# A change to a kernel

A Trainium2 kernel in raw Bass. Each change is traced through the code before it is run; then its result is given, and at the end why.

## The inputs

From the reference program:

~~~python
D_MODEL = 1024
BATCH = 1
SEQ = 2048
DEPTH = 1
D_MIX = D_MODEL
D_ATTN = D_MIX // 2
D_POOL = D_MIX - D_ATTN
HEAD_DIM = 64
N_Q_HEADS = D_ATTN // HEAD_DIM
N_KV_HEADS = 2
Q_PER_KV = N_Q_HEADS // N_KV_HEADS
D_KV = N_KV_HEADS * HEAD_DIM
WINDOW = 128
BLOCK = 128
N_BUCKETS = 32
MAX_DISTANCE = 128
POOL_WINDOWS = (2, 4, 8, 16)
N_POOL_GROUPS = len(POOL_WINDOWS)
POOL_GROUP = D_POOL // N_POOL_GROUPS
D_IN = 2 * D_ATTN + 2 * D_KV + 2 * D_POOL
EPS = 1e-6
NEG = -1e30
D_A = D_MODEL
D_B = D_MODEL
D_MIX_2 = D_A + D_B
N_GROUPS_A = 8
N_HEADS_B = 8
HEAD_DIM_B = D_B // N_HEADS_B
CHUNK = 128
SHORT_CONV = 3
FILTER_EMB = 33
FILTER_HIDDEN = 64
DECAY_TARGET = 1e-2
FAST_DECAY_PCT = 0.3
SLOW_DECAY_PCT = 1.5
D_IN_2 = 4 * D_A + 3 * D_B
_drawn_inputs = setup_inputs
def setup_inputs(seed=0):
    out = dict(first_inputs(seed))
    for name, value in second_inputs(seed + 1).items():
        if name != "x":
            out[name + "_2"] = value
    return out
def setup_inputs(seed=0):
    import zlib
    import numpy as np
    out = dict(_drawn_inputs(seed))
    spreads = {}
    factors = {'attn_sink': 8.0,
     'conv_b_2': 200.0,
     'filt_w1_2': 179.26,
     'filt_b1_2': 200.0,
     'filt_freq1_2': 200.0,
     'filt_w2_2': 168.854,
     'filt_b2_2': 200.0,
     'filt_freq2_2': 200.0,
     'filt_w3_2': 164.152,
     'filt_b3_2': 200.0,
     'filt_freq3_2': 200.0,
     'filt_w_out_2': 157.571,
     'sgu_norm_w_2': 11.095,
     'sgu_norm_b_2': 27.904,
     'sgu_b_2': 5.165,
     'conv_w_2': 2.972,
     'hyena_skip_2': 3.103}
    for name, (base, spread) in spreads.items():
        noise = np.random.default_rng([zlib.crc32(name.encode()), seed]).standard_normal(out[name].shape)
        drawn = base * np.exp(spread * noise) if base else spread * noise
        out[name] = __import__('jax').numpy.asarray(drawn.astype(out[name].dtype))
    for name, factor in factors.items():
        out[name] = (out[name] * factor).astype(out[name].dtype)
    return out
~~~

## The kernel

This version passes the check below. Parts that the changes do not touch are left out, as marked.

~~~python
import math
from contextlib import ExitStack
import concourse.bass as bass
import numpy as np
from concourse import mybir
F32 = mybir.dt.float32
F32R = mybir.dt.float32r
ALU = mybir.AluOpType
ACT = mybir.ActivationFunctionType
AX_X = mybir.AxisListType.X
P = 128
D = 1024
S = 2048
# ... lines 14 to 44 left out
HID = 64
def filter_row(eng, dst, src, rows, r, loaded):
    k, n = (0, 0) if r == 0 else ((r + 2) // 3, (r + 2) % 3)
    for half in range(2):
        row = bass.AP(src.tensor, (n * rows + k) * S + 1024 * half, [[0, HID], [1, 1024]])
        eng.dma_start(dst[HID * half:HID * half + HID], row).then_inc(loaded, 16)
def OPS_OF(rows):
    return 10 * rows - 9
def ROWS_OF(rows):
    return 3 * rows - 2
# ... lines 55 to 63 left out
def filter_op(v, link, W, q, acc, bufs, rows, row_in, row_used, first_rows_in=None):
# ... lines 65 to 67 left out
    def row(r):
# ... lines 69 to 74 left out
        return rows[r % 4]
# ... lines 76 to 104 left out
def first_block(nc, ctx, A, M, WOH, WOL, FH, FL, PS, kept, x1_d, h1_d, h2_d, wv_d):
    def sem(name):
        return ctx.enter_context(nc.semaphore(name))
# ... lines 108 to 111 left out
    def region(base, *dims):
        return region_of(M, base, *dims)
# ... lines 114 to 120 left out
    IDENT = region(48128, P)
# ... lines 122 to 149 left out
    WT = region(36643, HID)
# ... lines 151 to 252 left out
    def first_sync(sp, ahead_of_last, behind_mix, behind_stores):
        xt = A["x"].rearrange("o (i p) d -> p (o i) d", p=P)
        def tokens(c):
            chunk = slice(X_CHUNKS[c], X_CHUNKS[c + 1])
            sp.dma_start(X[:, chunk, :], xt[:, chunk, :]).then_inc(x_in[c], 16)
        tokens(0)
        for dst, name in ((RELT[0:32, :], "c_bucket"), (RELM[0:H, :], "c_relmask"), (RELB[0:32, :], "rel_bias")):
            sp.dma_start(dst, A[name]).then_inc(rel_in, 16)
        sp.dma_start(IDENT, A["c_ident"]).then_inc(norm_in, 16)
# ... lines 262 to 274 left out
        for half in range(2):
            p = slice(HID * half, HID * half + HID)
# ... lines 277 to 339 left out
        for half in range(2):
            p = slice(HID * half, HID * half + HID)
# ... lines 342 to 349 left out
        def rsqrt(dst, src, count, done, n=1):
# ... lines 351 to 365 left out
    def first_scalar(s, ahead_of_scale, ahead_of_square, behind_square):
        def scale_odd(i):
            s.wait_ge(rstd_done, i + 1)
            s.activation(X[:, i], X[:, i], ACT.Copy, scale=RS[:, i:i + 1]).then_inc(x_scaled[1], 1)
# ... lines 370 to 389 left out
        for j, (kind, g, _) in enumerate(turns1):
# ... lines 391 to 403 left out
            if kind == "u":
                if g:
                    s.wait_ge(pool_y, g)
                s.activation(PU[:, PAD:PAD + S], flat, ACT.Copy).then_inc(proj_evac, 1)
# ... lines 408 to 414 left out
            elif kind == "q":
                s.activation(Q[:, g], flat, ACT.Copy, scale=SCALE).then_inc(proj_evac, 1)
            elif kind == "k":
                s.activation(K[:, g], flat, ACT.Copy).then_inc(proj_evac, 1)
            elif kind == "v":
                s.activation(V.rearrange("p a b -> p (a b)"), flat, ACT.Copy).then_inc(proj_evac, 1)
# ... lines 421 to 426 left out
        def weights_high(k):
            s.activation(WOH[:, k], WOL[:, k].bitcast(F32), ACT.Copy).then_inc(woh_done, 1)
        def features_high(i):
# ... lines 430 to 433 left out
            s.activation(FH[:, i % 2, 0:4], GA[:, :, P * i:P * i + P], ACT.Copy).then_inc(fh_done, 1)
            s.activation(FH[:, i % 2, 4:8], FL[:, i % 2, 4:8].bitcast(F32), ACT.Copy).then_inc(fh_done, 1)
        for st, (n, g) in enumerate(STEPS):
            c0, c1 = cols_of(n)
            s.wait_ge(recip_done, st + 1)
            s.activation(SC[:, st % 3, 3, c0:c1], SC[:, st % 3, 3, c0:c1], ACT.Copy,
                         scale=SM[:, st % 3, 4, 3:4]).then_inc(last_prob_done, 1)
            for r in range(4):
# ... lines 442 to 445 left out
                s.activation(turned_keys(st % 2, r, nk), PS[:, 4 + r % 2, 0:nk], ACT.Copy).then_inc(pT_read, 1)
# ... lines 447 to 457 left out
        for i in range(NT):
# ... lines 459 to 475 left out
            s.activation(HS[:, i % 2], X1[:, i % 2], ACT.Copy, scale=RS2[:, i:i + 1]).then_inc(hs_done, 1)
# ... lines 477 to 484 left out
    def first_vector(v, ahead_of_last, behind_features):
# ... lines 486 to 513 left out
        for g, w in enumerate(POOL_WINDOWS):
# ... lines 515 to 531 left out
            for side, at in ((0, 0), (1, S - e)):
                link(v.tensor_tensor(PY[:, at:at + e], src[:, lo + at:lo + at + e], EDGE[:, g, e * side:e * side + e],
                                     ALU.mult))
                ins = v.tensor_tensor(PY[:, at:at + e], PY[:, at:at + e], PU[:, PAD + at:PAD + at + e], ALU.subtract)
                if side == 0:
# ... lines 537 to 644 left out
    def transposes(t, i, first, src, scaled, evac, done):
# ... lines 646 to 651 left out
        for k in range(KD):
            ins = t.transpose(PS[:, first + 2 * (i % 2) + k // 4, P * (k % 4):P * (k % 4) + P],
                              src[:, P * k:P * k + P], IDENT)
        ins.then_inc(done, 1)
    def first_tensor(t, ahead_of_turned):
# ... lines 657 to 729 left out
        def values(st):
# ... lines 731 to 734 left out
            def turned(r):
# ... lines 736 to 739 left out
                for x in range(len(ks)):
                    ins = t.transpose(PS[:, 4 + r % 2, P * x:P * x + P],
                                      SC[:, st % 3, r, c0 + P * x:c0 + P * x + P], IDENT)
# ... lines 743 to 811 left out
def parts_of(x, bits):
# ... lines 813 to 818 left out
    return out + [float(np.float32(x / SCALED))]
# ... lines 820 to 825 left out
def high_low(x):
    h = float(np.float32(x))
    return h, float(np.float32(x - h))
CH = 256
NCH = D // CH
# ... lines 831 to 833 left out
        def sem(name):
            return ctx.enter_context(nc.semaphore(name))
# ... lines 836 to 849 left out
def first_layer(v, link, x, vec, bufs, first, last):
# ... lines 851 to 883 left out
    def sine(x, n, r, rl, z, zl, zh2, zl2, odd, even, a, al, t1, t2, t3, t4):
        ts(n, x, float(np.float32(2 / math.pi)), MAGIC, MUL, ADD)
# ... lines 886 to 978 left out
def second_inputs(nc, A, PS, first, first_ctx, CC, HP, kept, h1_d, h2_d, vn_d, bi_d, u_d, gx_d, yb_d, wv_d):
    with ExitStack() as outer:
        def sem(name):
            return outer.enter_context(nc.semaphore(name))
# ... lines 983 to 997 left out
        def region(base, *dims):
            return region_of(MF, base, *dims)
# ... lines 1000 to 1006 left out
        W2 = region(8192, 3, HID)
        W3 = region(8384, HID)
        WT = region(8448, HID)
# ... lines 1010 to 1026 left out
        at = [0]
        def row_load(eng, r):
            if r >= 4:
                eng.wait_ge(row_used, r - 3)
            filter_row(eng, ROWS[r % 4], h1_d, HID, r, row_in[r % 4])
        def filter_work(v, n):
# ... lines 1033 to 1036 left out
            for _ in range(min(n, OPS_OF(HID) - at[0])):
                filter_op(v, link, W2, at[0], ACC, (TOT, BACK, MISS), ROWS, row_in, row_used)
                at[0] += 1
        def rows_behind(sp, a, n):
            for q in range(a, min(a + n, OPS_OF(HID))):
                r = row_used_by(q)
                if r is not None and r + 4 < ROWS_OF(HID):
                    row_load(sp, r + 4)
            return min(a + n, OPS_OF(HID))
# ... lines 1046 to 1060 left out
        with ExitStack() as ctx:
# ... lines 1062 to 1081 left out
            def values_sync(sp):
# ... lines 1083 to 1101 left out
                def behind_stores():
                    for i in (4, 5, 6, 7):
                        tokens(i)
                    for half in range(2):
                        p = slice(HID * half, HID * half + HID)
# ... lines 1107 to 1160 left out
            def values_scalar(s_, ahead_of_last):
                def values_high(c):
                    q = c % 4
                    high = WVH[:, 2 * q:2 * q + 2].rearrange("p k e -> p (k e)")
                    if c < 4:
                        s_.wait_ge(wv_in[q], 16)
                        s_.activation(high, WVL[:, 2 * q:2 * q + 2].rearrange("p k e -> p (k e)").bitcast(F32), ACT.Copy).then_inc(wh_done, 1)
                    else:
                        s_.wait_ge(wr_in[c % 2], 16 * ((c - 4) // 2 + 1))
                        s_.wait_ge(quarter_done, q + 1)
                        s_.activation(high, WR[:, c % 2], ACT.Copy).then_inc(wh_done, 1)
                def features_high(i):
# ... lines 1173 to 1180 left out
                    s_.activation(HX[:, high_at(i)], raw(i), ACT.Copy).then_inc(high_done, 1)
# ... lines 1182 to 1337 left out
        with ExitStack() as ctx:
# ... lines 1339 to 1374 left out
            def _(sp):
# ... lines 1376 to 1384 left out
                for d in range(2):
                    sp.dma_start(CC[HID * d:HID * d + HID, 0:CH], A["filt_w_out_2"][:, D * d:D * d + CH]).then_inc(kept.first_in, 16)
# ... lines 1387 to 1420 left out
            def _(s):
                def weights_high(w):
                    s.wait_ge(wr_in[w % 2], wr_count(w))
                    s.activation(WH[:, w % 2].rearrange("p k e -> p (k e)"), WR[:, w % 2], ACT.Copy).then_inc(wh_done, 1)
# ... lines 1425 to 1429 left out
                for j, (kind, n, _) in enumerate(tiles):
# ... lines 1431 to 1433 left out
                    if (kind, n) == ("hgate", 7):
                        s.wait_ge(arg3_done, 2)
                        s.activation(L3[2][0:HID], L3[1][0:HID], ACT.Sin).then_inc(sin3_done, 1)
                        s.activation(L3[2][HID:P, 1:S], L3[1][HID:P, S - 1:0:-1], ACT.Sin).then_inc(sin3_done, 1)
# ... lines 1438 to 1444 left out
                    elif kind == "third":
                        s.activation(L3[0], ps, ACT.Copy).then_inc(evac_done, 1)
# ... lines 1447 to 1452 left out
                    elif (kind, n) == LAST_TILE:
                        w = CW[:, 8 * CONV.index(kind) + n]
                        s.wait_ge(gx_stored, 16 * (n + 1))
                        for half in range(2):
                            s.wait_ge(last_half_done, half + 1)
                            part = slice(1024 * half, 1024 * half + 1024)
# ... lines 1459 to 1477 left out
            def _(v):
# ... lines 1479 to 1516 left out
                def third_angle(j):
# ... lines 1518 to 1522 left out
                    v.memset(L3[2][HID:P, 0:1], 0.0).then_inc(arg3_done, 1)
# ... lines 1524 to 1528 left out
                for j, (kind, n, _) in enumerate(tiles):
# ... lines 1530 to 1556 left out
                    if (kind, n) == ("x1", 6):
                        filter_work(v, OPS_OF(HID))
# ... lines 1559 to 1563 left out
            def _(t):
# ... lines 1565 to 1575 left out
                for j, (kind, n, _) in enumerate(tiles):
# ... lines 1577 to 1586 left out
                    elif kind == "third":
                        t.wait_ge(h2_done, 1)
                        for side in range(2):
                            for c in range(NTC):
                                p = slice(HID * (c // 2), HID * (c // 2) + HID)
                                ins = t.matmul(PS[HID * side:HID * side + HID, banks + c, :], W3[p],
                                               MISS[p, TC * (c % 2):TC * (c % 2) + TC], start=True, stop=True)
                    else:
                        w = slot_of[j]
                        t.wait_ge(wl_done, NV + w + 1)
                        for c in range(NTC):
# ... lines 1598 to 1604 left out
                            for k in range(KD):
                                wh, wl = WH[:, w % 2, k], WL[:, w % 2, k]
                                hh, hl = (HX[:, at:at + 4, k] for at in (high_at(4 * c), low_at(4 * c)))
# ... lines 1608 to 1617 left out
def reduce_angle(link, v, x, out, tmp):
    link(v.tensor_scalar(tmp, x, float(np.float32(0.5 / math.pi)), MAGIC, ALU.mult, ALU.add))
    link(v.tensor_scalar(tmp, tmp, MAGIC, None, ALU.subtract))
    for i, part in enumerate(TWO_PI):
        dst = out if i == len(TWO_PI) - 1 else x
        link(v.scalar_tensor_tensor(out=dst, in0=tmp, scalar=-part, in1=x, op0=ALU.mult, op1=ALU.add))
    two_pi = float(np.float32(2 * math.pi))
# ... lines 1625 to 1628 left out
def long_convolution(nc, A, CC, HP, KX, M, PS, kept, L, gx_d, u_d, ya_d, yb_d):
    with ExitStack() as ctx:
        def sem(name):
            return ctx.enter_context(nc.semaphore(name))
        def region(base, *dims):
            return region_of(M, base, *dims)
        STRIP = region(0, 32, P)
        INV = region(4096, 32, P)
        KS = region(8192, 3, 2, 512)
        KB = [region_of(KX, 0, 32 * CH), region(12288, 32 * CH)]
        UIN = region(20480, S)
        DEC = [region(22528 + 512 * i, 512) for i in range(4)]
        KABS = [region(11264 + 512 * i, 512) for i in range(2)]
        KSUM = region(24576, 512)
        WOC = [region_of(CC, 0, CH), region(25088, CH)]
        DELTA = region_of(CC, CH, CH)
        TNEG = region_of(CC, 2 * CH, 32)
        H3 = region_of(HP, 0, S)
        UB = region(25600, 32 * CH)
        GU = region(33792, S)
        UI = region(35840, S)
        GX = region(37888, 2, S // 2)
# ... lines 1651 to 1657 stand in the diff
        ONES = region(41548, 1)
        LAST = 2 * NCH - 1
        GX_LAST = region_of(HP, 0, 2, S // 2)
        YR, WR, GP = late_regions(KX)
        def by_bin(r):
            return r.rearrange("p (a c y) -> p a y c", a=16, y=2)
        def by_channel(r):
# ... lines 1665 to 1672 stand in the diff
            return GX_LAST[:, n % 2] if n // 2 == LAST else GX[:, n % 2]
        def ks_count(n):
            return 4 * n + 4 + n // 16 + 1
        def banks_of(n):
            return 2 * (n % 16 % 3), 2 * (n % 16 % 3) + 1
        def lag_of(cc):
            return 2 if cc == NCH - 1 else 1
        def sample_bank(kq):
            return 6 + kq % 2 if kq < 16 else 7
        const2_in = sem("c3b_in")
        fc_in = sem("fc_in")
        ones_set = sem("ones_set")
        rl_done = sem("rl_done")
        pm_done = sem("pm_done")
        chunk_in = [sem("chunk_in%d" % i) for i in range(2)]
        kgen_done = sem("kgen_done")
        decay_done = sem("decay_done")
        decay_in = [sem("decay_in%d" % i) for i in range(4)]
        k_weighted = sem("k_weighted")
        kabs_done = sem("kabs_done")
        kabs_added = sem("kabs_added")
        l1_done = sem("l1_done")
        l1_read = sem("l1_read")
# ... lines 1696 to 1702 stand in the diff
        kf_done = sem("kf_done")
        uf_done = sem("uf_done")
        ks_done = sem("ks_done")
        y_done = sem("y_done")
        inv_done = sem("inv_done")
        z_done = sem("z_done")
        it_done = sem("it_done")
        ia_done = sem("ia_done")
        yc_done = sem("yc_done")
        gu_in = sem("gu_in")
        gu_last_in = sem("gu_last_in")
        gx_in = [sem("gx_in%d" % i) for i in range(2)]
        gx_last_in = sem("gx_last_in")
        gx_used = sem("gx_used")
        skipped = sem("skipped")
        ya_done = sem("ya_done")
        ya_stored = kept.ya_stored
        block = ctx.enter_context(nc.Block())
        @block.sync
        def _(sp):
            def chunk_constants(cc):
                c0 = CH * cc
                if cc >= 2:
                    sp.wait_ge(k_weighted, 16 * (cc - 1))
                for d in range(2):
                    sp.dma_start(WOC[cc % 2][HID * d:HID * d + HID],
# ... lines 1729 to 1739 stand in the diff
            def gate_half(n):
                ug, half = n // 2, n % 2
                if ug == LAST:
                    sp.wait_ge(kgen_done, 16 * NCH)
                elif n >= 2:
                    sp.wait_ge(gx_used, n - 1)
                sp.dma_start(gate_part(n), gx_d[ug][:, 1024 * half:1024 * half + 1024]).then_inc(gx_last_in if ug == LAST else gx_in[half], 16)
            def gated_out(ug):
                sp.wait_ge(ya_done, ug + 1)
# ... lines 1749 to 1755 stand in the diff
            chunk_constants(1)
            channels_in(1)
            sp.wait_ge(kept.gx_stored, 128)
            for cc in range(NCH):
                gate_in(2 * cc)
                gate_half(4 * cc)
                gate_half(4 * cc + 1)
                if cc + 1 < NCH:
                    if cc + 2 < NCH:
                        chunk_constants(cc + 2)
                    channels_in(2 * cc + 2)
                    channels_in(2 * cc + 3)
                    gate_half(4 * cc + 2)
                    gated_out(2 * cc)
                    gate_in(2 * cc + 1)
                    gate_half(4 * cc + 3)
                    gated_out(2 * cc + 1)
            gate_in(LAST)
            gate_half(2 * LAST)
            gate_half(2 * LAST + 1)
            sp.wait_ge(ia_done, 4 * (LAST - 1))
# ... lines 1777 to 1787 left out
            gated_out(LAST - 1)
            gated_out(LAST)
# ... lines 1790 to 1792 left out
            sp.wait_ge(ya_stored[0], 16 * NCH)
        @block.gpsimd
        def _(g):
            for kq in range(16, 16 * NCH):
# ... lines 1797 to 1799 left out
        def _(s):
            def decays(kq):
                if kq == 0:
                    s.wait_ge(kept.first_in, 64)
                if kq >= 4:
                    s.wait_ge(k_weighted, kq - 3)
                for x in range(2):
                    s.activation(DEC[kq % 4][:, CH * x:CH * x + CH], DELTA, ACT.Exp,
                                 scale=TNEG[:, 2 * kq + x:2 * kq + x + 1]).then_inc(decay_done, 1)
            def absolute(kq):
                cc, j = kq // 16, kq % 16
                s.wait_ge(k_weighted, kq + 1)
                out = KB[cc % 2][:, 512 * j:512 * j + 512]
                if j == 0:
                    if cc:
                        s.wait_ge(l1_done, cc)
                    s.activation(KSUM, out, ACT.Abs).then_inc(kabs_done, 1)
                else:
# ... lines 1818 to 1831 stand in the diff
                else:
                    s.wait_ge(gu_in, 16 * (ug + 1))
                s.activation(gated(ug), gated(ug), ACT.Copy, scale=SKIP[:, ug:ug + 1]).then_inc(skipped, 1)
            def inverse_out(n):
                s.wait_ge(inv_done, n + 1)
                s.activation(UTB[:, n % 16], PS[:, 6, :].rearrange("p (y c) -> p y c", y=2), ACT.Copy).then_inc(z_done, 1)
            decays(0)
            for kq in range(16):
                if kq < 15:
# ... lines 1841 to 1848 stand in the diff
                    bank, ks = banks_of(n)[0], KS[:, p % 3]
                    s.wait_ge(kf_done, n + 1)
                    if n >= 3:
                        s.wait_ge(pm_done, n - 2)
                    for to in range(2):
                        s.activation(ks[HID * to:HID * to + HID, 0], PS[0:HID, bank, :], ACT.Copy).then_inc(ks_done, 1)
                    for to in range(2):
                        s.activation(ks[HID * to:HID * to + HID, 1], PS[HID:P, bank, :], ACT.Copy,
                                     scale=1.0 - 2.0 * to).then_inc(ks_done, 1)
                    if p == 0:
                        s.wait_ge(ks_done, ks_count(n) - 1)
                        s.activation(ks[0:1, 1, 0:CH], PS[HID:HID + 1, bank, 0:CH], ACT.Copy, scale=-1.0).then_inc(ks_done, 1)
                    if p >= lag_of(cc):
                        inverse_out(n - lag_of(cc))
                    if p:
                        if cc + 1 < NCH:
                            absolute(n + 15)
                        elif p in (12, 13):
                            s.wait_ge(au_done, 64)
                            features_high(s, kept, L, p - 12, 1)
                if cc + 1 == NCH:
                    s.wait_ge(uf_done, 64)
                    inverse_out(16 * cc + 14)
                    weights_high(s, kept, L, 0)
                    weights_high(s, kept, L, 1)
                    inverse_out(16 * cc + 15)
                    s.wait_ge(pm_done, 64)
                    weights_high(s, kept, L, 2)
                    skip(2 * cc)
                    weights_high(s, kept, L, 3)
                    skip(2 * cc + 1)
                    for n in range(4, W_EARLY):
                        weights_high(s, kept, L, n)
                    continue
                absolute(16 * cc + 31)
# ... lines 1884 to 1891 stand in the diff
            v.memset(ONES, 1.0).then_inc(ones_set, 1)
            def weighted(kq):
                cc, j = kq // 16, kq % 16
                v.wait_ge(kgen_done, kq + 1)
                if cc:
                    v.wait_ge(decay_in[kq % 4], 16 * ((kq - 16) // 4 + 1))
                else:
                    v.wait_ge(decay_done, 2 * kq + 2)
                if j == 0 and cc >= 2:
                    v.wait_ge(ia_done, 8 * (cc - 1))
                out = KB[cc % 2][:, 512 * j:512 * j + 512]
                v.tensor_tensor(out.rearrange("p (c x) -> p x c", x=2), PS[:, sample_bank(kq), :].rearrange("p (x c) -> p x c", x=2),
                                DEC[kq % 4].rearrange("p (x c) -> p x c", x=2), ALU.mult).then_inc(k_weighted, 1)
            def summed(kq):
                cc, j = kq // 16, kq % 16
                if j:
                    v.wait_ge(kabs_done, kq + 1)
                    if j > 1:
                        v.wait_ge(kabs_added, 15 * cc + j - 1)
                    v.tensor_tensor(KSUM, KSUM, KABS[j % 2], ALU.add).then_inc(kabs_added, 1)
            def filter_turned(cc, groups):
                for g in groups:
                    n = 16 * cc + g
                    if g == 0:
# ... lines 1916 to 1928 stand in the diff
                cc, ct = ug // 2, ug % 2
                v.wait_ge(z_done, 16 * cc + 16)
                for h in halves:
                    c = P * ct + 64 * h
                    v.transpose(KTC[cc % 2][:, c:c + 64], UTC[:, c:c + 64]).then_inc(it_done, 1)
            def norm(cc):
                v.wait_ge(l1_done, cc + 1)
                for ct in range(2):
                    v.tensor_scalar(RL[:, cc % 2, ct:ct + 1], PS[:, 6 + ct, 0:1], 1e-6, None, ALU.add).then_inc(l1_read, 1)
                v.wait_ge(l1_read, 2 * cc + 2)
                v.reciprocal(RL[:, cc % 2], RL[:, cc % 2]).then_inc(rl_done, 1)
            def gate(ug):
                cc = ug // 2
                v.wait_ge(rl_done, cc + 1)
                v.wait_ge(skipped, ug + 1)
                gu = gated(ug).rearrange("p (m i) -> p i m", i=32)
                for q in range(4):
                    v.wait_ge(ia_done, 4 * ug + q + 1)
                    v.scalar_tensor_tensor(out=gu[:, 8 * q:8 * q + 8], in0=PS[:, 4 + q, :].rearrange("p (i m) -> p i m", m=64),
                                           scalar=RL[:, cc % 2, ug % 2:ug % 2 + 1], in1=gu[:, 8 * q:8 * q + 8],
                                           op0=ALU.mult, op1=ALU.add).then_inc(yc_done, 1)
            def gate_product(ug):
                v.wait_ge(yc_done, 4 * ug + 4)
                for half in range(2):
                    if ug == LAST:
                        v.wait_ge(gx_last_in, 32)
                    else:
                        v.wait_ge(gx_in[half], 16 * (ug + 1))
                    part = gated(ug)[:, 1024 * half:1024 * half + 1024]
                    ins = v.tensor_tensor(part, part, gate_part(2 * ug + half), ALU.mult).then_inc(gx_used, 1)
                v.wait_ge(gx_used, 2 * ug + 2)
                v.sem_inc(ya_done, 1)
            for kq in range(16):
# ... lines 1962 to 1975 stand in the diff
                    u, ks = PS[:, banks_of(n)[1], :], KS[:, p % 3]
                    v.wait_ge(uf_done, n + 1)
                    v.wait_ge(ks_done, ks_count(n))
                    if n:
                        v.wait_ge(y_done, n)
                    v.tensor_tensor(PM[:, 0], u, ks[:, 0], ALU.mult)
                    v.tensor_tensor(PM[0:HID, 1], u[HID:P], ks[0:HID, 1], ALU.mult)
                    v.tensor_tensor(PM[HID:P, 1], u[0:HID], ks[HID:P, 1], ALU.mult).then_inc(pm_done, 1)
                    v.wait_ge(pm_done, n + 1)
                    v.tensor_tensor(UTB[:, p], PM[:, 0].rearrange("p (y c) -> p y c", y=2),
                                    PM[:, 1].rearrange("p (y c) -> p y c", y=2), ALU.subtract).then_inc(y_done, 1)
                    if cc + 1 < NCH:
# ... lines 1988 to 1993 stand in the diff
                    weights_low(v, kept, L, 0)
                    weights_low(v, kept, L, 1)
                    outputs_turned(2 * cc)
                    weights_low(v, kept, L, 2)
                    outputs_turned(2 * cc + 1)
                    weights_low(v, kept, L, 3)
                    gate(2 * cc)
                    gate_product(2 * cc)
                    gate(2 * cc + 1)
                    gate_product(2 * cc + 1)
                    for n in range(4, W_EARLY):
                        weights_low(v, kept, L, n)
                    continue
                if cc + 1 < NCH:
                    filter_turned(cc + 1, range(0, 1))
                    summed(16 * cc + 30)
                    filter_turned(cc + 1, range(1, 2))
                    summed(16 * cc + 31)
                    filter_turned(cc + 1, range(2, 6))
                    outputs_turned(2 * cc, (0,))
                    filter_turned(cc + 1, range(6, 11))
# ... lines 2015 to 2033 stand in the diff
                    if cc:
                        t.wait_ge(chunk_in[cc % 2], 32 * ((cc + 1) // 2))
                    else:
                        t.wait_ge(kept.first_in, 64)
                if kq >= 16:
                    t.wait_ge(k_weighted, kq)
                elif kq >= 2:
                    t.wait_ge(k_weighted, kq - 1)
                if j == 0 and cc >= 2:
                    t.wait_ge(yc_done, 8 * (cc - 1))
                if j == 0 and cc:
                    t.wait_ge(l1_read, 2 * cc)
                for x in range(2):
                    for d in range(2):
                        p = slice(HID * d, HID * d + HID)
                        ins = t.matmul(PS[p, sample_bank(kq), CH * x:CH * x + CH], h3[p, 2 * j + x], WOC[cc % 2][p],
                                       start=True, stop=True)
                ins.then_inc(kgen_done, 1)
            def filter_first(cc):
# ... lines 2053 to 2058 stand in the diff
                        t.wait_ge(kt_done, n - 3)
                    t.matmul(PS[:, n % 4, :], AF, KTC[cc % 2][:, 16 * g:16 * g + 16], start=True, stop=True).then_inc(ak_done, 1)
                ksum = KSUM.rearrange("p (c x) -> p x c", x=2)
                t.wait_ge(kabs_added, 15 * cc + 15)
                if cc:
                    t.wait_ge(z_done, 16 * cc)
                if not cc:
                    t.wait_ge(ones_set, 1)
                for x in range(2):
# ... lines 2068 to 2097 stand in the diff
                if n:
                    t.wait_ge(z_done, n)
                if bp == 0:
                    t.wait_ge(l1_read, n // 8 + 2)
                    if n:
                        t.wait_ge(yc_done, n // 2)
                for x in range(2):
                    ins = t.matmul(PS[:, 6, CH * x:CH * x + CH], INV[:, 2 * bp + x], UTB[:, bp, x],
                                   start=True, stop=True)
                ins.then_inc(inv_done, 1)
            def second_stage(cc):
                t.wait_ge(kt_done, 16 * cc + 16)
                t.wait_ge(ut_done, 8 * cc + 8)
                def forms(p):
                    n = 16 * cc + p
                    if p >= 3:
# ... lines 2114 to 2121 left out
                for p in range(16):
# ... lines 2123 to 2127 left out
                    if cc + 1 < NCH:
                        generate(n + 16)
                for n in range(16 * cc + 16 - lag_of(cc), 16 * cc + 16):
                    inverse(n)
            def inverse_first(ug):
                cc, ct = ug // 2, ug % 2
                t.wait_ge(it_done, 2 * ug + 2)
                t.wait_ge(z_done, 16 * cc + 16)
                t.wait_ge(l1_read, 2 * cc + (4 if cc + 1 < NCH else 2))
                it = KTB[cc % 2]
                for q in range(4):
                    if ct:
                        t.wait_ge(yc_done, 4 * ug - 3 + q)
                    for x in range(8):
                        i = 8 * q + x
                        ins = t.matmul(PS[:, 4 + q, HID * x:HID * x + HID], it[:, i // 2, i % 2, P * ct:P * ct + P], AI,
                                       start=True, stop=True)
# ... lines 2145 to 2156 stand in the diff
                if cc + 1 == NCH:
                    t.wait_ge(pm_done, 64)
                    first_products(t, kept, L, PS, 0)
                    first_products(t, kept, L, PS, 1)
                    inverse_first(2 * cc)
                    first_products(t, kept, L, PS, 2)
                    inverse_first(2 * cc + 1)
                    for n in range(3, W_EARLY - 1):
                        first_products(t, kept, L, PS, n)
# ... lines 2166 to 2179 stand in the diff
W_EARLY = 6
W_AT = ([2048 * n for n in range(10)] + [25600 + 2048 * n for n in range(4)] + [38912, None])
YH_AT, YL_AT = (34816, 36864), (21504, 23552)
class Late:
    def __init__(self, nc, KX):
        at = [(w, w + 1024) if w is not None else (33792, 20480) for w in W_AT]
        self.WH = [placed(nc, "WH_%d" % n, h, [D], F32R) if h else on_top(nc, "WH_%d" % n, [D], F32R) for n, (h, _) in enumerate(at)]
        self.WL = [placed(nc, "WL_%d" % n, l, [D], F32R) for n, (_, l) in enumerate(at)]
        self.YH = [placed(nc, "YH_%d" % i, YH_AT[i], [KY, P], F32R) for i in range(2)]
        self.YL = [placed(nc, "YL_%d" % i, YL_AT[i], [KY, P], F32R) for i in range(2)]
        self.YR, self.WR, self.GP = late_regions(KX)
def place_of(i, k):
    return (k + KD * (i % 2)) % KY
def part_of(i, half):
    return slice(place_of(i, KD * half), place_of(i, KD * half) + KD)
def features_high(s, kept, L, i, half):
    s.wait_ge(kept.y_in[i], 32 - 16 * half)
    part = part_of(i, half)
    s.activation(L.YH[i][:, part], L.YR[:, i, part], ACT.Copy).then_inc(kept.yh_done, 1)
# ... lines 2199 to 2202 left out
def weights_high(s, kept, L, n):
    s.wait_ge(kept.wo_in[n % W_SLOTS], 16 * (n // W_SLOTS + 1))
    s.activation(L.WH[n][:, :], L.WR[:, n % W_SLOTS], ACT.Copy).then_inc(kept.wh_done, 1)
# ... lines 2206 to 2208 left out
def product(t, L, PS, i, n, half):
    at = place_of(i, W_ORDER[n])
    yh, yl = L.YH[i % 2][:, at], L.YL[i % 2][:, at]
    wh, wl = (w[n][:, TC * half:TC * half + TC] for w in (L.WH, L.WL))
    dst = PS[:, 2 * (i % 2) + half, :]
    t.matmul(dst, yh, wh, start=(n == 0), stop=False)
    t.matmul(dst, yl, wh, start=False, stop=False)
    return t.matmul(dst, yh, wl, start=False, stop=(n == KY - 1))
# ... lines 2217 to 2229 left out
def output(nc, A, HP, PS, kept, L, x1_d, ya_d, yb_d, out, o_stored):
    with ExitStack() as ctx:
        def sem(name):
            return ctx.enter_context(nc.semaphore(name))
# ... lines 2234 to 2250 left out
        def _(sp):
# ... lines 2252 to 2254 left out
            for b in range(2):
                sp.wait_ge(kept.ya_stored[b], 16 * NCH)
# ... lines 2257 to 2287 left out
        def _(s):
            def tile_high(i):
                s.wait_ge(y_in[i % 2], 32 * (i // 2 + 1))
                s.wait_ge(mm_done, i - 1)
                s.activation(L.YH[i % 2][:, :], YR[:, i % 2], ACT.Copy).then_inc(yh_done, 1)
# ... lines 2293 to 2346 left out
def build(nc, A, out):
    with ExitStack() as ctx:
        PS = ctx.enter_context(nc.psum_tensor("PS", [P, 8, 512], F32))
        x1_d = scratch(nc, "x1_scratch", (S, D))
        vn_d = scratch(nc, "vn_scratch", (S, D))
        h1_d = scratch(nc, "h1_scratch", (3, HID, S))
# ... lines 2353 to 2373 left out
def t5_buckets():
    rel = np.arange(-255, 256)
    n = np.abs(rel)
    nf = np.maximum(n, 1).astype(np.float32)
    big = 8 + (np.log(nf / np.float32(8)) / np.float32(math.log(16.0)) * np.float32(8)).astype(np.int32)
# ... lines 2379 to 2381 left out
    return onehot.astype(np.float32), np.broadcast_to(mask, (H, REL)).astype(np.float32).copy()
def fft_constants():
# ... lines 2384 to 2386 left out
    c64 = np.zeros((64, 2, 32))
# ... lines 2388 to 2390 left out
    fwd = np.zeros((2, 32, 2, 2, 2, 32))
    for s in range(2):
        fwd[:, :, s, s] = c64.reshape(2, 32, 2, 32)
    inv64 = np.linalg.inv(c64.reshape(64, 64))
    inva = np.zeros((2, 2, 32, 32, 2))
    for s in range(2):
        inva[s, :, :, :, s] = inv64[:, :32].reshape(2, 32, 32)
# ... lines 2398 to 2400 left out
    for bb in range(32):
        re = np.zeros((2, 2, 32, 64))
        im = np.zeros((2, 2, 32, 64))
# ... lines 2404 to 2414 left out
        re, im = re.reshape(128, 64), im.reshape(128, 64)
        strips.append(np.concatenate([re, im], 1))
        inverse.append(np.linalg.inv(np.concatenate([re, im], 1)))
    f = np.float32
    second = np.concatenate([np.stack(strips, 1).reshape(P, -1), np.stack(inverse, 1).reshape(P, -1)], 1)
    return fwd.reshape(P, P).astype(f), inva.reshape(P, 64).astype(f), np.ascontiguousarray(second.astype(f))
def double_sine(x, quarter=0):
# ... lines 2422 to 2428 left out
    return (np.where(n & 1, c, s) * np.where(n & 2, -1, 1)).astype(np.float32)
def position_features():
    f = np.float32
    pos = np.arange(S, dtype=f)
    t = pos * f(1 / (S - 1))
    w = f(2 * math.pi) * pos[:, None] / f(S)
    bands = np.linspace(1e-4, 15, 16).astype(f)[None]
    z = np.concatenate([t[:, None], double_sine(bands * w, 1), -double_sine(bands * w)], axis=1).T
    c = z * f(4097)
    high = c - (c - z)
    return np.ascontiguousarray(np.stack([z, high, z - high])), t
def constants():
    c = {}
    c["c_ident"] = np.eye(P, dtype=np.float32)
    c["c_bucket"], c["c_relmask"] = t5_buckets()
    t = np.arange(S)
    ends = []
    for w in POOL_WINDOWS:
        count = np.minimum(t + w - w // 2, S) - np.maximum(t - w // 2, 0)
        ends.append(np.concatenate([1.0 / count[:PAD // 2], 1.0 / count[-PAD // 2:]]))
# ... lines 2449 to 2458 stand in the diff
    c["c_tneg"] = np.ascontiguousarray(-pos[at].reshape(P, 32))
    lo, hi = math.log(1e-2) / 1.5, math.log(1e-2) / 0.3
    c["c_delta"] = np.abs(np.linspace(lo, hi, D).astype(np.float32))
    later = c["c_delta"].reshape(NCH, 1, 1, 1, CH)[1:]
    c["c_decay"] = np.exp(later * c["c_tneg"].T.reshape(1, 16, 2, P, 1)).transpose(0, 1, 3, 2, 4).reshape(-1, P, 2 * CH).copy()
    return c
def columns(a):
    return np.ascontiguousarray(np.asarray(a).reshape(-1, P).T)
_INS = ["x", "pre_norm_g", "w_in", "rel_bias", "attn_sink", "pool_w", "pool_scale", "w_out", "post_norm_g",
        "pre_norm_w_2", "w_in_2", "conv_w_2", "conv_b_2", "filt_w1_2", "filt_b1_2", "filt_freq1_2", "filt_w2_2",
        "filt_b2_2", "filt_freq2_2", "filt_w3_2", "filt_b3_2", "filt_freq3_2", "filt_w_out_2", "hyena_skip_2",
        "sgu_norm_w_2", "sgu_norm_b_2", "sgu_w_2", "sgu_b_2", "w_out_2", "post_norm_w_2"]
def kernel(**inputs):
    import concourse.bacc as _bacc
    from concourse.bass_utils import run_bass_kernel_spmd as _run
    nc = _bacc.Bacc("TRN2", target_bir_lowering=False, num_devices=1)
# ... lines 2475 to 2479 left out
    arrays["conv"] = np.ascontiguousarray(taps.reshape(24, P, 4).transpose(1, 0, 2).reshape(P, 96))
# ... lines 2481 to 2483 left out
    arrays["sgu_b_2"] = np.ascontiguousarray(inputs["sgu_b_2"].reshape(-1))
# ... lines 2485 to 2492 left out
~~~

## The check

Each version is built for the chip and then run in the instruction-level simulator with its race detector on. The run must end, and the outputs must be finite and agree with the reference within bounds. A version can fail by a data race, a semaphore race, a deadlock, NaN or inf, wrong values, a read of memory that it has not written, or a refusal by the build. The simulator fills memory that was never written with NaN and refuses most reads of bytes that still belong to an earlier tile. The race detector takes semaphore waits and drains, with what follows from them, as order. Queue order serves between TensorE's matmuls and transposes, except in the row-tile case below; on another engine it does not order a compute instruction's write after an earlier compute instruction's read, whatever the distance. It also counts as data races, when nothing orders them, two engines on one PSUM bank and 32-partition quadrant, reads included; two matmuls from different row tiles of one tiling mode into one bank and quadrant; and two Pool instructions in which different Q7 cores both read or both write the same 16 partitions, the cores being counted from each operand's start partition. A wait on an engine's compute instruction covers its earlier compute instructions. Most reads of SBUF or PSUM bytes last written under another tensor's name are refused, padding included.

## Change 1, to the kernel above

~~~diff
--- before.py
+++ after.py
@@ -1651,7 +1651,7 @@
         PM = region(39936, 2, 512)
         IDENT = region(40960, P)
         AF = region(41088, P)
-        AFU = region(41216, 2, P)
+        AFU = region(41216, HID)
         AI = region(41472, HID)
         SKIP = region(41536, KD)
         RL = region(41544, 2, 2)
@@ -1665,8 +1665,8 @@
             return r.rearrange("p (a c y) -> p c a y", a=16, y=2)
         UTB, UTC = by_bin(UB), by_channel(UB)
         KTB, KTC = [by_bin(b) for b in KB], [by_channel(b) for b in KB]
-        UIC = UI.rearrange("p (a c y) -> p c a y", a=8, y=2)
-        UIP = UI.rearrange("p (a c y) -> p a y c", a=8, y=2)
+        UIN_BLOCKS = UIN.rearrange("p (n t) -> p t n", t=64)
+        UI_BLOCKS = UI.rearrange("p (q c i) -> p q i c", c=32, i=16)
         def gated(ug):
             return UIN if ug == LAST else GU
         def gate_part(n):
@@ -1696,7 +1696,6 @@
         ak_done = sem("ak_done")
         kt_done = sem("kt_done")
         uin_in = sem("uin_in")
-        utr_done = sem("utr_done")
         ui_done = sem("ui_done")
         au_done = sem("au_done")
         ut_done = sem("ut_done")
@@ -1729,11 +1728,11 @@
                                  A["filt_w_out_2"][:, D * d + c0:D * d + c0 + CH]).then_inc(chunk_in[cc % 2], 16)
             def channels_in(ug):
                 if ug:
-                    sp.wait_ge(utr_done, 4 * ug)
+                    sp.wait_ge(ui_done, ug)
                 sp.dma_start(UIN, u_d[ug]).then_inc(uin_in, 16)
             def gate_in(ug):
                 if ug == LAST:
-                    sp.wait_ge(utr_done, 4 * LAST + 4)
+                    sp.wait_ge(ui_done, LAST + 1)
                 elif ug:
                     sp.wait_ge(ya_stored[(ug - 1) % 2], 16 * ((ug + 1) // 2))
                 sp.dma_start(gated(ug), u_d[ug]).then_inc(gu_last_in if ug == LAST else gu_in, 16)
@@ -1749,7 +1748,7 @@
                 sp.dma_start(ya_d[ug], gated(ug)).then_inc(ya_stored[ug % 2], 16)
             sp.wait_ge(kept.u_stored, 128)
             channels_in(0)
-            for dst, name in ((AF, "c_fwd"), (AFU.rearrange("p a b -> p (a b)"), "c_fwd_u"), (AI, "c_inv"),
+            for dst, name in ((AF, "c_fwd"), (AFU, "c_fwd_u"), (AI, "c_inv"),
                               (SKIP, "hyena_skip_2"), (IDENT, "c_ident")):
                 sp.dma_start(dst, A[name]).then_inc(const2_in, 16)
             sp.dma_start(M[:, 0:8192], A["c_fft"]).then_inc(fc_in, 16)
@@ -1818,14 +1817,6 @@
                     if 15 * cc + j > 2:
                         s.wait_ge(kabs_added, 15 * cc + max(j - 2, 0))
                     s.activation(KABS[j % 2], out, ACT.Abs).then_inc(kabs_done, 1)
-            def inputs_out(ug):
-                for q in range(4):
-                    n = 4 * ug + q
-                    s.wait_ge(utr_done, n + 1)
-                    if q == 0 and ug:
-                        s.wait_ge(au_done, 8 * ug)
-                    s.activation(UIP[:, 2 * q:2 * q + 2], PS[:, q % 2, :].rearrange("p (a y c) -> p a y c", a=2, y=2),
-                                 ACT.Copy).then_inc(ui_done, 1)
             def skip(ug):
                 if ug == LAST:
                     s.wait_ge(gu_last_in, 16)
@@ -1841,8 +1832,6 @@
                     decays(kq + 1)
                 absolute(kq)
             s.wait_ge(const2_in, 16 * 5)
-            inputs_out(0)
-            inputs_out(1)
             for cc in range(NCH):
                 for p in range(16):
                     n = 16 * cc + p
@@ -1884,8 +1873,6 @@
                 for n in range(16 * cc + 16 - lag_of(cc), 16 * cc + 16):
                     inverse_out(n)
                 skip(2 * cc)
-                inputs_out(2 * cc + 2)
-                inputs_out(2 * cc + 3)
                 skip(2 * cc + 1)
         @block.vector
         def _(v):
@@ -1916,13 +1903,17 @@
                         v.wait_ge(kabs_done, 16 * cc + 16)
                     v.wait_ge(ak_done, n + 1)
                     v.transpose(KTC[cc % 2][:, 16 * g:16 * g + 16], PS[:, n % 4, :]).then_inc(kt_done, 1)
-            def inputs_turned(ug):
+            def inputs_split(ug):
+                v.wait_ge(uin_in, 16 * (ug + 1))
+                if ug:
+                    v.wait_ge(au_done, 2 * ug)
+                v.transpose(UI_BLOCKS, UIN_BLOCKS).then_inc(ui_done, 1)
+            def inputs_turned(ug, pair):
                 ct = ug % 2
-                for g in range(4):
-                    n = 4 * ug + g
-                    v.wait_ge(au_done, 2 * n + 2)
-                    if g == 0 and ct == 0 and ug:
-                        v.wait_ge(it_done, 2 * ug)
+                v.wait_ge(au_done, 2 * ug + pair + 1)
+                if ug >= 2:
+                    v.wait_ge(it_done, 2 * ug - 2)
+                for g in (2 * pair, 2 * pair + 1):
                     v.transpose(UTC[:, P * ct + 32 * g:P * ct + 32 * g + 32],
                                 PS[:, 2 * (g % 2):2 * (g % 2) + 2, :].rearrange("p x (c i) -> p c x i", i=16)).then_inc(ut_done, 1)
             def outputs_turned(ug, halves=(0, 1)):
@@ -1962,14 +1953,21 @@
                 weighted(kq)
                 if kq > 1:
                     summed(kq - 2)
+                if kq == 5:
+                    inputs_split(0)
+                elif kq in (8, 11):
+                    inputs_turned(0, kq // 11)
+                if kq == 11:
+                    inputs_split(1)
+                elif kq == 14:
+                    inputs_turned(1, 0)
+            inputs_turned(1, 1)
             filter_turned(0, range(0, 1))
             summed(14)
             filter_turned(0, range(1, 2))
             summed(15)
             filter_turned(0, range(2, 16))
             norm(0)
-            inputs_turned(0)
-            inputs_turned(1)
             for cc in range(NCH):
                 for p in range(16):
                     n = 16 * cc + p
@@ -1988,6 +1986,8 @@
                         weighted(n + 16)
                         if p >= 2:
                             summed(n + 14)
+                        if p == 8:
+                            inputs_split(2 * cc + 2)
                     elif p in (13, 14):
                         features_low(v, kept, L, p - 13, 1)
                 if cc + 1 == NCH:
@@ -2015,19 +2015,21 @@
                     outputs_turned(2 * cc, (1,))
                     filter_turned(cc + 1, range(11, 16))
                     norm(cc + 1)
+                    inputs_turned(2 * cc + 2, 0)
                 outputs_turned(2 * cc + 1)
+                if cc + 1 < NCH:
+                    inputs_turned(2 * cc + 2, 1)
+                    inputs_split(2 * cc + 3)
                 gate(2 * cc)
                 if cc + 1 < NCH:
-                    inputs_turned(2 * cc + 2)
+                    inputs_turned(2 * cc + 3, 0)
+                    inputs_turned(2 * cc + 3, 1)
                 gate_product(2 * cc)
-                if cc + 1 < NCH:
-                    inputs_turned(2 * cc + 3)
                 gate(2 * cc + 1)
                 gate_product(2 * cc + 1)
         @block.tensor
         def _(t):
             h3 = H3.rearrange("p (m i) -> p i m", i=32)
-            u16 = UIN.rearrange("p (k i) -> p i k", i=16)
             def generate(kq):
                 cc, j = kq // 16, kq % 16
                 if j == 0:
@@ -2053,6 +2055,8 @@
                 t.wait_ge(k_weighted, 16 * cc + 16)
                 if cc:
                     t.wait_ge(pm_done, 16 * cc)
+                else:
+                    t.wait_ge(ut_done, 8)
                 for g in range(16):
                     n = 16 * cc + g
                     if g >= 4:
@@ -2068,30 +2072,20 @@
                     for ct in range(2):
                         ins = t.matmul(PS[:, 6 + ct, 0:1], ksum[:, x, P * ct:P * ct + P], ONES, start=(x == 0), stop=(x == 1))
                 ins.then_inc(l1_done, 1)
-            def inputs_turn(ug):
-                t.wait_ge(uin_in, 16 * (ug + 1))
-                if ug % 2 == 0:
+            def inputs_first(ug, pair):
+                t.wait_ge(ui_done, ug + 1)
+                if pair or ug:
+                    t.wait_ge(ut_done, 4 * ug + 2 * pair)
+                if pair == 0 and ug >= 2 and ug % 2 == 0:
                     t.wait_ge(kt_done, 8 * ug + 16)
-                else:
-                    t.wait_ge(ut_done, 4 * ug - 1)
-                for q in range(4):
-                    n = 4 * ug + q
-                    if q >= 2:
-                        t.wait_ge(ui_done, n - 1)
-                    for r in range(4):
-                        ins = t.transpose(PS[:, q % 2, P * r:P * r + P], u16[:, 4 * q + r], IDENT)
-                    ins.then_inc(utr_done, 1)
-            def inputs_first(ug):
-                t.wait_ge(ui_done, 4 * ug + 4)
-                for g in range(4):
-                    n = 4 * ug + g
-                    if g >= 2:
-                        t.wait_ge(ut_done, n - 1)
-                    elif g == 1 and ug % 2:
-                        t.wait_ge(ut_done, 4 * ug)
-                    for x in range(2):
-                        t.matmul(PS[:, 2 * (g % 2) + x, :], AFU[:, x], UIC[:, 32 * g:32 * g + 32],
-                                 start=True, stop=True).then_inc(au_done, 1)
+                for x in range(2):
+                    for g in (2 * pair, 2 * pair + 1):
+                        rows = slice(32 * g, 32 * g + 32)
+                        for side in range(2):
+                            at = 1024 * side + 512 * x
+                            ins = t.matmul(PS[HID * side:HID * side + HID, 2 * (g % 2) + x, :], AFU[rows], UI[rows, at:at + 512],
+                                           start=True, stop=True)
+                ins.then_inc(au_done, 1)
             def inverse(n):
                 bp = n % 16
                 t.wait_ge(y_done, n + 1)
@@ -2145,12 +2139,15 @@
                     ins.then_inc(ia_done, 1)
             for kq in range(16):
                 generate(kq)
-            t.wait_ge(const2_in, 16 * 5)
+                if kq == 8:
+                    t.wait_ge(const2_in, 16 * 5)
+                    inputs_first(0, 0)
+                elif kq == 11:
+                    inputs_first(0, 1)
+                elif kq == 14:
+                    inputs_first(1, 0)
+            inputs_first(1, 1)
             filter_first(0)
-            inputs_turn(0)
-            inputs_first(0)
-            inputs_turn(1)
-            inputs_first(1)
             t.wait_ge(fc_in, 16)
             for cc in range(NCH):
                 second_stage(cc)
@@ -2166,14 +2163,14 @@
                     continue
                 if cc + 1 < NCH:
                     filter_first(cc + 1)
-                    inputs_turn(2 * cc + 2)
+                    inputs_first(2 * cc + 2, 0)
                 inverse_first(2 * cc)
                 if cc + 1 < NCH:
-                    inputs_first(2 * cc + 2)
-                    inputs_turn(2 * cc + 3)
+                    inputs_first(2 * cc + 2, 1)
+                    inputs_first(2 * cc + 3, 0)
                 inverse_first(2 * cc + 1)
                 if cc + 1 < NCH:
-                    inputs_first(2 * cc + 3)
+                    inputs_first(2 * cc + 3, 1)
 KY = 2 * KD
 W_SLOTS = 3
 W_ORDER = list(range(KD, KY)) + list(range(KD))
@@ -2449,10 +2446,7 @@
     c["c_edge"] = np.concatenate(ends).astype(np.float32)
     c["c_feat"], pos = position_features()
     c["c_fwd"], c["c_inv"], c["c_fft"] = fft_constants()
-    c["c_fwd_u"] = np.zeros((P, 2, P), np.float32)
-    for x in range(2):
-        c["c_fwd_u"][x::2, x] = c["c_fwd"][:HID]
-    c["c_fwd_u"] = c["c_fwd_u"].reshape(P, 2 * P)
+    c["c_fwd_u"] = np.tile(c["c_fwd"][0:HID:2, 0:HID], (4, 1))
     d, m, i = np.meshgrid(np.arange(2), np.arange(64), np.arange(32), indexing="ij")
     at = 32 * m + i
     at = np.where(d == 1, (S - at) % S, at)
~~~

### Trace

1. Hunks in order.
 - AFU shrinks from [P,2,P] to [P,64] at 41216. AI stays at 41472.
 - UIC and UIP views go. UIN_BLOCKS is [P,64,32] and UI_BLOCKS is [P,4,16,32].
 - `utr_done` goes.
 - Sync: `channels_in` and `gate_in(LAST)` wait on `ui_done` in units of one per ug. The AFU load is direct.
 - Scalar: `inputs_out` and its calls go.
 - Vector: `inputs_split` is new. `inputs_turned` takes a pair, with new `au_done` and `it_done` counts. Calls move into the kq loop, to p == 8, and to the tail.
 - Tensor: `inputs_turn` goes. `inputs_first(ug, pair)` does K=32, M=64 matmuls into banks 0..3. `filter_first(0)` gains `ut_done` 8.
 - Constants: c_fwd_u becomes a [128,64] tile.

2. Does the new arithmetic give the same transform? Old UI partition k came from time 16k+i, with k = 4m+2s+x, so time = 64m+32s+16x+i. New: UIN is split as time = 64n+t with t = 16q+i, and the 32x32 transpose puts u[32r+c, 64n+16q+i] at partition 32r+n, column 512q+16c+i. The matmul reads `at = 1024 * side + 512 * x`, so q = 2*side+x, which matches s = side. Rows 0:64:2 and columns 0:64 of c_fwd are the s=s'=0 block, and the output lands on partitions 64*side. Columns stay (c, i), as `inputs_turned` reads them. Values agree.

3. Operands. v.transpose with 64 blocks of 32 in SBUF has at most three free dims. The matmul row starts are 0, 32, 64 and 96, output starts are 0 and 64, and 512 fp32 fills one bank. c_fwd_u [128,64] matches AFU, and AFU ends at 41280, below AI. Both operands are written before reading: UI by the split (`ui_done`), AFU by the five loads (`const2_in` 80, waited at kq == 8).

4. Do two row tiles meet in one bank and quadrant? Pair 0: g=0 uses banks 0 and 1, g=1 uses 2 and 3. Pair 1: g=2 returns to 0 and 1 after `ut_done` 4*ug+2, when both transposes of pair 0 have read. The next ug waits for 4*ug. The two sides of one g share a row tile and use different quadrants. `generate` for kq < 16 is in banks 6 and 7. `filter_first(0)` waits for `ut_done` 8, and an even ug >= 2 waits for `kt_done` 8*ug+16 (32 at ug=2, the whole of filter 1). These are separated.

5. Prologue by numbers. The split at kq 5 needs `uin_in` 16 and gives `ui_done` 1. PE after generate(8) runs inputs_first(0,0), au 1; Vector at kq 8 waits for au 1, ut becomes 2. After generate(11), PE waits for ut 2 and gives au 2; Vector waits for au 2, ut 4, then split(1) needs `uin_in` 32, whose DMA waited for `ui_done` 1. After generate(14), PE needs ui 2 and ut 4, au 3; Vector's kq 14 gives ut 6. Then au 4, ut 8. It moves without a cycle.

6. UI and UIN reuse. `inputs_split(ug)` waits for `au_done` 2*ug, so all matmuls reading UI for ug-1 are done. `channels_in(ug)` waits for `ui_done` ug, so UIN has been read. `gate_in(LAST)` waits for 8, the total of `ui_done`. These hold.

7. UB reuse. inputs_turned(2cc+2) writes channels 0..127 after `it_done` 4cc+2, covering outputs_turned(2cc). For 2cc+3 it is 4cc+4, covering the other half. The preceding `z_done` 16cc+16 wait orders the Scalar writes. UB at 25600..33792 is written earlier than before, but no printed region of this block overlaps it.

8. Tail for cc=0. Vector: inputs_turned(2,0) needs au 5, from PE after filter_first(1). outputs_turned(1), then inputs_turned(2,1) needs au 6, from PE after inverse_first(0). split(3) needs au 6 and uin 64. gate(0) needs `ia_done` 1 to 4. inputs_turned(3,0) needs au 7. inputs_turned(3,1) needs au 8, from PE after inverse_first(1), which waits for `yc_done` of gate(0), already issued. No cycle there.

9. The unit of `au_done` changed, so are all waiters converted? Old: one increment per (g, x), 8 per ug, 64 in all over 8 ugs. New: `ins.then_inc(au_done, 1)` stands outside both loops, one per call. Calls: (0,0), (0,1), (1,0), (1,1), then four for each of cc = 0, 1, 2, which is 16. Vector's largest wait is 2*7+1+1 = 16, which agrees. The removed `inputs_out` held one old wait, 8*ug.
 Another one remains in Scalar's second-stage loop: `elif p in (12, 13): s.wait_ge(au_done, 64)` followed by `features_high(s, kept, L, p - 12, 1)`. It is printed outside the hunks and no hunk changes it. It guarded UI, since YH[0] at 34816..36864 and YH[1] at 36864..38912 cover UI at 35840..37888.

10. Following it: in cc = 3, p = 12, n = 60, Scalar waits for `au_done` >= 64 with the semaphore ending at 16. `inverse_out` from n = 60 on is never issued, so `z_done` stalls at 59 (n - 2 = 58 was the last issued). PE's `inverse` for n = 60 waits for `z_done` 60. Vector soon wants `ks_done` for n = 61, which Scalar never writes. Nothing else increments `au_done`, and its last increment, inputs_first(7,1), comes before second_stage(3). The hang is certain on every schedule.

11. Weighing: values, tiles, banks and buffer reuse all follow. No race or refusal was found on the printed lines before cc = 3. The one fault is the stale threshold 64 against a total of 16, so the forecast is a deadlock in the last chunk on the Scalar queue.

Verdict before the run: it deadlocks (chance of passing: 2 in 100).

### Result

The version deadlocked.

~~~text
DeadlockException: Deadlock detected!
simulate(): machine quiescent with 13 timeline(s) still parked — deadlock:
  Core 0: ACT is stuck at I-17319 (EventSemaphore, just before kernel.py:2195): au_done (Sem178) is 16 and must be >= 64. Everything found on this core that adds to it has run; PE I-19961 (Matmult, kernel.py:2086) is the last in program order.
  Core 0: SP is stuck at I-16466 (DMACopy, kernel.py:2224): wl_done (Sem120) is 0 and must be >= 1. DVE I-18617 (TensorTensor, kernel.py:2205) would add 1, but comes 17 instructions after I-18590, where DVE is stuck; 15 more instructions would add to it.
  Core 0: DVE is stuck at I-18590 (EventSemaphore, just before kernel.py:1979): ks_done (Sem174) is 248 and must be >= 252. ACT I-17323 (Activation, kernel.py:1843) would add 1, but comes 3 instructions after I-17319, where ACT is stuck; 11 more instructions would add to it.
  Core 0: PE is stuck at I-20094 (Matmult, kernel.py:2099): z_done (Sem171) is 59 and must be >= 60. ACT I-17328 (Activation, kernel.py:1828) would add 1, but comes 7 instructions after I-17319, where ACT is stuck; 4 more instructions would add to it.
  Core 0: PL is stuck at I-20272 (EventSemaphore, just before kernel.py:2278): barrier_Pool_Activation_PE_DVE_SP_gather (Sem96) is 0 and must be >= 4. ACT I-20263 (Drain, just before kernel.py:2202) would add 1, but comes 35 instructions after I-17319, where ACT is stuck; 7 more instructions would add to it.
~~~

## Trying a fix

Steps 9 and 10 found this. ACT is stuck because au_done is 16 and must be >= 64, with every increment already run. DVE (ks_done 248 of 252) and PE (z_done 59 of 60) wait behind ACT. The repair restates that wait in the new unit.

~~~diff
--- before.py
+++ after.py
@@ -1854,5 +1854,5 @@
                             absolute(n + 15)
                         elif p in (12, 13):
-                            s.wait_ge(au_done, 64)
+                            s.wait_ge(au_done, 16)
                             features_high(s, kept, L, p - 12, 1)
                 if cc + 1 == NCH:
~~~

The sixteenth increment is on the last matmul of inputs_first(7, 1), so 16 still means that every read of UI is over before features_high writes 35840..37888. It comes before second_stage(3), so ACT can go on. The remaining risk is a fault in the end of chunk 3 or in the output block, which the hang hid. The printed counts and overlaps there are unchanged, so that risk is small. Chance of passing: 93 in 100.

The patched version passed the check.

The patched version passes, so the hang is gone and, under the race detector, nothing it had hidden fails; it was not run on a chip. The patch cures the fault. `s.wait_ge(au_done, 16)` still holds ACT until the last `inputs_first(7, 1)` has read UI, the order that 64 gave before the change. It adds no further order and gives up no part of the change.

## Why change 1 failed

A wait for at least a count can pass only if the increments in the whole program reach that count. The counts here come from the printed code. Before the change each matmul of `inputs_first` added 1, so 64 was the full total and meant that UI had been read for the last time. The change moved the increment out of the loops but left this wait in the old unit. A chip would hang too, since no instruction can raise the semaphore to 64 (not run on one).

The trace in hindsight. The forecast was right, and for the true cause. Step 9 decided it by recounting the semaphore and finding the unchanged waiter; step 10 followed it to the parked engines. One phrase in step 10 is false: "`inverse_out` from n = 60 on is never issued". In the pass for n = 60, `inverse_out(58)` is issued before the wait; the first one never issued is `inverse_out(59)`, due at n = 61. Its figures for `z_done` hold. The patched version differs from the failing one only in the threshold, so the check found no race, wrong value or refusal in the new matmuls, transposes and buffer reuse of steps 2 to 8.

To carry over. When a change alters how many times a semaphore is incremented, recount its final total and compare every wait on that semaphore, including those outside the diff that guard a later reuse of the buffer.
